# A change to a kernel

A Trainium2 kernel in Tile for eight cores. Each change is traced through the code before it is run; then its result is given, and at the end why.

## The inputs

From the reference program:

~~~python
D_MODEL = 1024
BATCH = 1
SEQ = 512
DEPTH = 1
PLE_DIM = 256
D_CONV = 512
CONV_A_WIDTH = 3
N_HEADS = 4
HEAD_K = 128
HEAD_V = 128
D_DN_K = N_HEADS * HEAD_K
D_DN_V = N_HEADS * HEAD_V
CONV_DN_WIDTH = 3
CHUNK = 64
D_FF = 4 * D_MODEL
EPS = 1e-6
SPLITS = (D_CONV, D_CONV, D_CONV, 2 * D_DN_K + D_DN_V, D_DN_V,
          N_HEADS, N_HEADS, N_HEADS, N_HEADS, D_MODEL, D_MODEL)
D_IN_PROJ = sum(SPLITS)
kernel_name = "hybrid_gated_conv_deltanet_encoder_block"
_drawn_inputs = setup_float32
def setup_float32(seed: int = 0) -> dict:
    key = jax.random.key(0)
    ks = jax.random.split(key, 24)
    L = DEPTH
    f32 = jnp.float32
    def dense(k, fan_in, fan_out):
        return jax.random.normal(k, (L, fan_in, fan_out), f32) * fan_in ** -0.5
    def gain(k, n):
        return 1.0 + 0.02 * jax.random.normal(k, (L, n), f32)
    a_log_f = jnp.log(jax.random.uniform(ks[5], (L, N_HEADS), f32, 1.0, 16.0))
    a_log_b = jnp.log(jax.random.uniform(ks[6], (L, N_HEADS), f32, 1.0, 16.0))
    def dt_bias(k):
        u = jax.random.uniform(k, (L, N_HEADS), f32)
        dt = jnp.exp(u * (jnp.log(0.1) - jnp.log(0.001)) + jnp.log(0.001))
        return dt + jnp.log(-jnp.expm1(-dt))
    return {
        "x": jax.random.normal(ks[0], (BATCH, SEQ, D_MODEL), f32),
        "p": jax.random.normal(ks[1], (DEPTH, BATCH, SEQ, PLE_DIM), f32),
        "g_mix": gain(ks[2], D_MODEL),
        "w_in": dense(ks[3], D_MODEL, D_IN_PROJ),
        "conv_a": jax.random.normal(ks[4], (L, CONV_A_WIDTH, D_CONV), f32) * CONV_A_WIDTH ** -0.5,
        "conv_qkv": jax.random.normal(ks[7], (L, CONV_DN_WIDTH, 2 * D_DN_K + D_DN_V), f32) * CONV_DN_WIDTH ** -0.5,
        "a_log_f": a_log_f,
        "a_log_b": a_log_b,
        "dt_bias_f": dt_bias(ks[8]),
        "dt_bias_b": dt_bias(ks[9]),
        "g_dn_norm": gain(ks[10], HEAD_V),
        "w_a_out": dense(ks[11], D_CONV, D_MODEL),
        "w_dn_out": dense(ks[12], D_DN_V, D_MODEL),
        "w_o": dense(ks[13], D_MODEL, D_MODEL),
        "g_ffn": gain(ks[14], D_MODEL),
        "w_ff1": dense(ks[15], D_MODEL, D_FF),
        "w_ff2": dense(ks[16], D_FF, D_MODEL),
        "g_ple": gain(ks[17], D_MODEL),
        "w_ple_gate": dense(ks[18], D_MODEL, D_MODEL),
        "w_ple_proj": dense(ks[19], PLE_DIM, D_MODEL),
        "g_final": 1.0 + 0.02 * jax.random.normal(ks[20], (D_MODEL,), f32),
    }
def setup_float32(seed=0):
    import zlib
    import numpy as np
    out = dict(_drawn_inputs(seed))
    spreads = {}
    factors = {'g_mix': 2.929,
     'a_log_f': 24.317,
     'g_dn_norm': 35.199,
     'g_ffn': 13.674,
     'g_ple': 200.0,
     'g_final': 25.949,
     'dt_bias_f': 51.32,
     'w_ple_gate': 24.48,
     'p': 8.0,
     'w_ple_proj': 8.0}
    for name, (base, spread) in spreads.items():
        noise = np.random.default_rng([zlib.crc32(name.encode()), seed]).standard_normal(out[name].shape)
        drawn = base * np.exp(spread * noise) if base else spread * noise
        out[name] = __import__('jax').numpy.asarray(drawn.astype(out[name].dtype))
    for name, factor in factors.items():
        out[name] = (out[name] * factor).astype(out[name].dtype)
    return out
def setup_inputs():
    return {k: jnp.asarray(v).astype(jnp.bfloat16) for k, v in setup_float32(0).items()}
~~~

## The kernel

This version passes the check below. Parts that the changes do not touch are left out, as marked.

~~~python
import numpy as np
import ml_dtypes
import concourse.bass as bass
import concourse.tile as tile
from concourse import mybir
BF = mybir.dt.bfloat16
F32 = mybir.dt.float32
F16 = mybir.dt.float16
SYNC = mybir.DependencyInfo(mybir.DependencyClass.Sync, mybir.DependencyReason.DATA)
NOSYNC = mybir.DependencyInfo(mybir.DependencyClass.NoSync, mybir.DependencyReason.DATA)
ACT = mybir.ActivationFunctionType
# ... lines 12 to 17 stand in the diff
        "w_ff1": (None, None, eight),
        "w_ff2": (None, eight, None),
    }
def _tables():
    i = np.arange(128)
    j_, i_ = np.meshgrid(i, i, indexing="ij")
    ident = (j_ == i_).astype(np.float32)
    anti = (j_ + i_ == 127).astype(np.float32)
    incl = (i_ >= j_).astype(np.float32)
    masks = []
    for b in (1, 2, 4, 8, 16, 32, 64):
        same = (j_ // (2 * b)) == (i_ // (2 * b))
        masks.append((same & ((j_ // b) % 2 == 0) & ((i_ // b) % 2 == 1)).astype(np.float32))
    fold = ((j_ % 64) == (i_ % 64)).astype(np.float32)
    low = (j_ > i_).astype(np.float32)
    perms = np.stack([ident, anti], axis=1).astype(ml_dtypes.bfloat16)
    bf = np.stack([incl, low, fold] + masks, axis=1).astype(ml_dtypes.bfloat16)
    return perms, bf
def kernel(tc, ins, outs):
# ... lines 37 to 41 left out
    w_in = ins["w_in"][0].rearrange("(k p) c -> p k c", p=128)
    from contextlib import ExitStack
    with ExitStack() as es:
        sb = es.enter_context(tc.sbuf_pool(name="sb", bufs=1))
        pp = es.enter_context(tc.psum_pool(name="pp", bufs=1))
        def T(name, shape, dt=BF):
            return sb.tile(shape, dt, name=name)
        def TT(name, shape, dt, tag, bufs):
            return sb.tile(shape, dt, name=name, tag=tag, bufs=bufs)
        def PS(shape, dt=F32, tag="ps"):
            return pp.tile(shape, dt, name=tag, tag=tag, bufs={"ps": 4, "pq": 2, "pf": 2}[tag])
# ... lines 53 to 55 left out
        rec_g = T("rec_g", [128, 8, 4, 32])
        rec_o = T("rec_o", [128, 8, 64])
        rec_h = [T(f"rec_h{i}", [128, 8, 2, 64]) for i in range(H_PIECES)]
        rec_f = [T(f"rec_f{i}", [128, 8, len(p), 64]) for i, p in enumerate(F_PIECES)]
# ... lines 60 to 65 left out
        def table(name, after=()):
            p = nc.scalar.preload_act_table_set(name)
            for a in after:
                tc.add_manual_dep(p.ins, a.ins.name, NOSYNC, reason="table order")
            def use(a):
                tc.add_manual_dep(a.ins, p.ins.name, NOSYNC, reason="table order")
                return a
            return use
        with tc.manual_schedule(engines={mybir.EngineType.SP}):
# ... lines 75 to 86 left out
            def keep_warm(n, width):
                for _ in range(n):
                    nc.tensor.matmul(ps_w[:, 0:width], lhsT=warm[:, 0:128], rhs=warm[:, 0:width], start=True, stop=True)
# ... lines 90 to 102 left out
            nc.gpsimd.dma_start(out=rows[40:48, :], in_=ins["g_ple"][0].rearrange("(k c) -> k c", c=128))
            nc.gpsimd.dma_start(out=rows[48:49, :], in_=ins["g_dn_norm"][:, :])
            wq = {}
            w_qkv = TT("w_qkv", [128, 3, 8, 128], BF, "s_q", 1)
            w_bxcz = TT("w_bxcz", [128, 4, 8, 128], BF, "s_b", 1)
            w_ab = T("w_ab", [128, 8, 16])
            cb = T("cb", [128, 10, 128])
            for i, (nm, off) in enumerate((("k", 2048), ("q", 1536), ("v", 2560))):
                wq[nm] = w_qkv[:, i]
                nc.sync.dma_start(out=wq[nm], in_=w_in[:, :, bass.ds(off + hd * 128, 128)])
                if i == 0:
                    nc.sync.dma_start(out=w_ab[:], in_=w_in[:, :, 3584:3600])
                    nc.sync.dma_start(out=cb[:], in_=t_bf[:])
            for i, (nm, off) in enumerate((("b", 0), ("x", 1024), ("c", 512), ("z", 3072))):
                wq[nm] = w_bxcz[:, i]
                nc.sync.dma_start(out=wq[nm], in_=w_in[:, :, bass.ds(off + hd * 128, 128)])
            wg = {}
            w_gate2 = TT("w_gate2", [128, 2, 8, 256], BF, "s_g", 1)
            for i, (nm, off) in enumerate((("ga", 3600), ("gd", 4624))):
                wg[nm] = w_gate2[:, i]
                nc.sync.dma_start(out=wg[nm], in_=w_in[:, :, bass.ds(off + hd * 256, 256)])
            w_a = T("w_a", [128, 4, 1024])
            nc.sync.dma_start(out=w_a[:], in_=ins["w_a_out"][0].rearrange("(k p) c -> p k c", p=128))
            w_d = T("w_d", [128, 4, 1024])
            nc.sync.dma_start(out=w_d[:], in_=ins["w_dn_out"][0].rearrange("(k p) c -> p k c", p=128))
            x_own = T("x_own", [64, 1024])
            p_own = T("p_own", [64, 256])
            for s in range(2):
                st = pid * 32 if s == 0 else 480 - pid * 32
                nc.sync.dma_start(out=x_own[32 * s:32 * s + 32, :], in_=ins["x"][0, bass.ds(st, 32), :])
                nc.sync.dma_start(out=p_own[32 * s:32 * s + 32, :], in_=ins["p"][0, 0, bass.ds(st, 32), :])
            gf = T("gf", [128, 512])
            for s in range(2):
                src = ins["g_final"][512 * s:512 * s + 512]
                nc.sync.dma_start(out=gf[64 * s:64 * s + 64, :], in_=src.unsqueeze(0).to_broadcast([64, 512]))
            w_o = T("w_o", [128, 8, 1024])
            nc.sync.dma_start(out=w_o[:], in_=ins["w_o"][0].rearrange("(k p) c -> p k c", p=128))
        ident = cp[:, 0, :]
        perm = T("perm", [128, 128], F16)
        nc.vector.tensor_copy(perm[:], cp[:, bass.ds(dr, 1), :].rearrange("p o c -> p (o c)"))
        incl, low = cb[:, 0, :], cb[:, 1, :]
# ... lines 144 to 150 stand in the diff
        eps_t = T("eps_t", [128, 1], F32)
        nc.vector.memset(eps_t[:], EPS)
        xT = TT("xT", [128, 8, 512], F16, "s_xT", 1)
# ... lines 154 to 156 left out
        perm_n = T("perm_n", [128, 4, 128], F16)
        ln_exp = []
        def stat(n):
            junk = TT(f"junk{n}", [128, 1024], BF, "f2k", 6)
            if n % 2 == 0:
                nc.scalar.activation(junk[:], x_sb[n], ACT.Square, accum_out=ssq[:, n:n + 1])
# ... lines 163 to 165 left out
        def normalize(hf):
            hs = slice(2 * hf, 2 * hf + 2)
            tab_ln(nc.scalar.activation(lnx[:, hs], ssq[:, hs], ACT.Ln, scale=1.0 / 1024, bias=eps_t[:]))
            ln_exp.append(tab_ln(nc.scalar.activation(rx[:, hs], lnx[:, hs], ACT.Exp, scale=-0.5)))
            for n in (2 * hf, 2 * hf + 1):
                if hf == 0:
                    nc.scalar.activation(perm_n[:, n, :], perm[:], ACT.Copy, scale=rx[:, n:n + 1])
                else:
                    nc.vector.tensor_scalar(out=perm_n[:, n, :], in0=perm[:], scalar1=rx[:, n:n + 1], scalar2=None, op0=ALU.mult)
        def transposes(hf):
            for k in range(8):
                ps = PS([128, 256], tag=("ps", "pf")[k % 2])
                for n in range(2):
                    nc.tensor.matmul(ps[:, 128 * n:128 * n + 128], lhsT=x_sb[2 * hf + n][:, 128 * k:128 * k + 128],
# ... lines 180 to 186 stand in the diff
        ps = PS([128, 36], BF)
        nc.tensor.transpose(ps[:], rows1[:], ident[0:36, 0:36])
        tap2 = T("tap2", [128, 2, 3, 12], F32)
# ... lines 190 to 195 left out
        diag = T("diag", [128, 4, 3, 128], F16)
        for j in range(3):
            nc.vector.tensor_scalar(out=diag[:, 1, j, :], in0=ident, scalar1=taps[:, j, 1:2], scalar2=None, op0=ALU.mult)
        for t in (0, 2):
            for j in range(3):
                nc.gpsimd.tensor_scalar(diag[:, t, j, :], ident, taps[:, j, t:t + 1], None, op0=ALU.mult)
        gm = T("gm", [128, 8], F32)
        ps = PS([128, 8], BF)
        nc.tensor.transpose(ps[:], rows0[:], ident[0:8, 0:8])
        nc.vector.tensor_copy(gm[:], ps[:])
        ps = PS([128, 16])
        nc.tensor.matmul(ps[:], lhsT=ones_b[0:1, :], rhs=sc_row[:], start=True, stop=True)
        sc_all = T("sc_all", [128, 16], F32)
        nc.vector.tensor_copy(sc_all[:], ps[:])
# ... lines 210 to 229 stand in the diff
        nc.gpsimd.tensor_copy(tapa[:, 12:24].rearrange("p (j h) -> p j h", h=4), pc[:, 0:12].rearrange("p (j h) -> p j h", h=4)[:, ::-1, :])
        taps_a = T("taps_a", [128, 3], F32)
# ... lines 232 to 275 stand in the diff
                nc.tensor.matmul(ps_ab[:, n, :], lhsT=xT[:, k, 128 * n:128 * n + 128], rhs=w_ab[:, k, :],
                                 start=(k == 0), stop=(k == 7))
        sp_in = T("sp_in", [128, 2, 4], F32)
        nc.vector.tensor_scalar(out=sp_in[:, 0], in0=ps_ab[:, :, bass.ds(4 * dr + hd + 8, 1)].rearrange("p n o -> p (n o)"),
# ... lines 280 to 285 stand in the diff
        nc.vector.tensor_scalar(out=gpos[:], in0=sp[:, 0:4], scalar1=nega[:], scalar2=6.0e4, op0=ALU.mult, op1=ALU.min)
# ... lines 287 to 305 stand in the diff
        nr2b = T("nr2b", [128, 4], F32)
        NT = T("NT", [128, 4, 128], F16)
        nm_all = TT("nm_all", [128, 7, 4, 128], F16, "big", 1)
        nm = [nm_all[:, l] for l in range(7)]
# ... lines 310 to 344 stand in the diff
                ps = PS([128, 2, 128])
                for n in range(2):
# ... lines 347 to 352 stand in the diff
                    for n in range(2):
                        if g == 0:
                            nc.tensor.matmul(ps[:, n, :], lhsT=ident, rhs=X[g][:, n, :], start=True, stop=False)
                        nc.tensor.matmul(ps[:, n, :], lhsT=P[g][:, n, :], rhs=Y[g][:, n, :], start=(g == 1), stop=True)
                    Xn = TT(f"X{l}{g}", [128, 2, 128], F16, f"X{g}", 2)
                    if g == 0:
                        nc.scalar.activation(Xn[:], ps[:], ACT.Copy)
                    else:
                        nc.vector.tensor_tensor(Xn[:], ps[:], X[g][:], ALU.add)
                    X[g] = Xn
            for g in range(2):
                ps = PS([128, 2, 128])
                for n in range(2):
                    nc.tensor.matmul(ps[:, n, :], lhsT=Y[g][:, n, :], rhs=P[g][:, n, :], start=True, stop=True)
# ... lines 367 to 426 stand in the diff
            nc.tensor.matmul(ps[:], lhsT=P[n // 2][:, n % 2, :], rhs=vk[:, n, :], start=True, stop=True)
            if n % 2 == 0:
# ... lines 429 to 442 stand in the diff
                nc.tensor.matmul(ps[:], lhsT=MT[:, n - 1, :], rhs=S[-1][:], start=False, stop=True)
# ... lines 444 to 454 stand in the diff
            for n in (2 * g, 2 * g + 1):
                s = slice(128 * (n % 2), 128 * (n % 2) + 128)
# ... lines 457 to 490 stand in the diff
        cc.wait_inc(cc.sems[1], inc, acquire=[rec_o[:]])
        tab_ln2 = table("natural_log_exp_and_others", exp_tanh)
# ... lines 493 to 507 stand in the diff
            eng(t[:, :, 32:64], rec_e[:, 1:8:2, m, ::-1])
            return t
        def act_copy(o, i):
            return nc.scalar.activation(o, i, ACT.Copy)
        zg = T("zg", [128, 4, 64])
# ... lines 513 to 522 stand in the diff
            nc.tensor.transpose(ps[:, k, :], p_own[:, 128 * k:128 * k + 128], ident[0:64, 0:64])
        nc.vector.tensor_copy(pT[:], ps[:])
        osq = T("osq", [128, 256])
        nc.scalar.activation(osq[:], os_[:].rearrange("p h c -> p (h c)"), ACT.Square)
        ps = PS([128, 256])
        nc.tensor.matmul(ps[:], lhsT=ones_b[:], rhs=osq[:], start=True, stop=True)
# ... lines 529 to 535 stand in the diff
        nc.vector.tensor_tensor(yd[:], oz[:], ro[:].rearrange("p (h c) -> p h c", h=4), ALU.mult)
        ya = unpack("ya", 0, nc.vector.tensor_copy)
        sg = T("sg", [128, 2, 8, 64])
# ... lines 539 to 549 stand in the diff
            for mm in range(4):
                m = 4 * g + mm
                for k in range(4):
                    nc.tensor.matmul(ps[:, mm, :], lhsT=w_a[:, k, 128 * m:128 * m + 128], rhs=ya[:, k, :], start=(k == 0), stop=(k == 3))
            nc.vector.tensor_tensor(ma[:, 4 * g:4 * g + 4], ps[:], sg[:, 0, 4 * g:4 * g + 4], ALU.mult)
        md = TT("md", [128, 8, 64], F32, "f2k", 6)
        mg = T("mg", [128, 8, 64])
        for g in range(4):
            ps = PS([128, 2, 64])
            gs = slice(2 * g, 2 * g + 2)
# ... lines 560 to 563 left out
            nc.vector.tensor_tensor(md[:, gs], ps[:], sg[:, 1, gs], ALU.mult)
            nc.vector.tensor_tensor(mg[:, gs], md[:, gs], ma[:, gs], ALU.add)
        h1 = T("h1", [128, 8, 64], F32)
        hsq = T("hsq", [128, 8, 2, 64])
        for g in range(H_PIECES):
            gs = slice(2 * g, 2 * g + 2)
            ps = PS([128, 2, 64], tag=("pq", "pf")[g % 2])
            for mm in range(2):
                m = 2 * g + mm
                nc.tensor.matmul(ps[:, mm, :], lhsT=x_own[:, 128 * m:128 * m + 128], rhs=ident[0:64, 0:64], start=True, stop=False)
                for k in range(8):
                    nc.tensor.matmul(ps[:, mm, :], lhsT=w_o[:, k, 128 * m:128 * m + 128], rhs=mg[:, k, :], start=False, stop=(k == 7))
# ... lines 576 to 584 stand in the diff
            nc.tensor.matmul(ps[:, 0:64], lhsT=ones_b[:], rhs=hsq[:, k, 0, :], start=(k == 0), stop=(k == 7))
        for k in range(8):
            nc.tensor.matmul(ps[:, 64:65], lhsT=hsq[:, k].rearrange("p a c -> p (a c)"), rhs=ones_b[:, 0:1], start=(k == 0), stop=(k == 7))
        rh = T("rh", [128, 65], F32)
        nc.vector.tensor_scalar(out=rh[:], in0=ps[:], scalar1=1.0 / 1024, scalar2=EPS, op0=ALU.mult, op1=ALU.add)
        h1r = T("h1r", [128, 8, 64])
        nc.vector.tensor_tensor(h1r[:], h1[:], rh[:, 0:64].unsqueeze(1).to_broadcast([128, 8, 64]), ALU.mult)
        r2c = T("r2c", [128, 1], F32)
        nc.vector.reciprocal(r2c[:], rh[:, 64:65])
        rh4 = T("rh4", [128, 1], F32)
        nc.vector.scalar_tensor_tensor(out=rh4[:], in0=rh[:, 64:65], scalar=4.0 * EPS, in1=rh[:, 64:65], op0=ALU.mult, op1=ALU.mult)
        ps_f = [PS([128, 512], tag="ps") for m in range(4)]
        def ffn1(g):
            for m in range(4):
                for kk in range(2):
                    k = 2 * g + kk
                    nc.tensor.matmul(ps_f[m][:], lhsT=w_1[:, k, 128 * m:128 * m + 128], rhs=rec_h[g][:, :, kk, :],
# ... lines 602 to 604 left out
        w_2 = TT("w_2", [128, 4, 1024], BF, "s_x", 1)
        load_after(w_2, ins["w_ff2"][0], last_h)
        w_gt = []
        for i, tag in enumerate(("s_xT", "s_g")):
            t = TT(f"w_g{i}", [128, 4, 1024], BF, tag, 1)
            load_after(t, ins["w_ple_gate"][0, 512 * i:512 * i + 512], last_h)
            w_gt.append(t)
        fa = TT("fa", [128, 4, 512], BF, "big", 1)
        for m in range(4):
            r = TT(f"fr{m}", [128, 512], F32, "f2k", 6)
# ... lines 615 to 620 left out
            else:
                nc.scalar.activation(fa[:, m, :], r[:], ACT.Square)
# ... lines 623 to 628 left out
        for d, m in order:
# ... lines 630 to 632 left out
            if m == 3:
                i, j = piece_of[d]
                src = psd[d][:].rearrange("p (s c) -> p s c", c=64)
# ... lines 636 to 648 left out
        ps = PS([128, 512], tag="ps")
# ... lines 650 to 665 left out
        def gate(i):
# ... lines 667 to 706 left out
        for c in range(2):
            cs = slice(256 * c, 256 * c + 256)
# ... lines 709 to 716 left out
        ps = PS([128, 2])
# ... lines 718 to 725 left out
        for c in range(2):
            cs = slice(256 * c, 256 * c + 256)
# ... lines 728 to 730 left out
        for c in range(2):
            for h in range(2):
                for s in range(2):
                    col = slice(512 * h + 256 * c, 512 * h + 256 * c + 256)
                    if s == 0:
                        dst = out[0, 0:256, col].rearrange("(R r) c -> r R c", r=32)
                        src = rec_y[c][64 * h:64 * h + 32, :, :]
                    else:
                        dst = out[0, 256:512, col].rearrange("(R r) c -> r R c", r=32)
                        src = rec_y[c][64 * h + 32:64 * h + 64, ::-1, :]
                    (nc.sync, nc.scalar, nc.gpsimd, nc.sync)[2 * h + s].dma_start(out=dst, in_=src)
~~~

## The check

Each version is built for the chip and then run in the instruction-level simulator with its race detector on. The run must end, and the outputs must be finite and agree with the reference within bounds. A version can fail by a data race, a semaphore race, a deadlock, NaN or inf, wrong values, a read of memory that it has not written, or a refusal by the build. The simulator fills memory that was never written with NaN and refuses most reads of bytes that still belong to an earlier tile. Tile gives a tile its slot at its first write; tiles of one tag take their slots in the order in which the code first writes them, while other ready work may be reordered; a deadlock over slots is found when the kernel is built.

## Change 1, to the kernel above

~~~diff
--- before.py
+++ after.py
@@ -12,6 +12,7 @@
 ALU = mybir.AluOpType
 GROUPS = [list(range(8))]
 EPS = 1e-6
+FILL = (500, 900, 260, 700, 500, 450, 250, 400, 300, 300, 300)
 def input_shard_spec():
     eight = ("core_a", "core_b", "hbm")
     return {
@@ -144,7 +145,9 @@
         fold_f = T("fold_f", [128, 128], F32)
         nc.gpsimd.tensor_copy(fold_f[:], cb[:, 2, :])
         ones_b = T("ones_b", [128, 128])
-        nc.gpsimd.memset(ones_b[:], 1.0)
+        nc.vector.memset(ones_b[:], 1.0)
+        one_t = T("one_t", [128, 1], F32)
+        nc.vector.memset(one_t[:], 1.0)
         half = T("half", [128, 8], F32)
         nc.vector.memset(half[:, 0:4], 0.5)
         nc.vector.memset(half[:, 4:8], -0.5)
@@ -180,7 +183,7 @@
                                      rhs=perm_n[:, 2 * hf + n, :], start=True, stop=True)
                 keep_warm(1, 256)
                 dst = xT[:, k, 256 * hf:256 * hf + 256]
-                if k in (1, 4, 7):
+                if k in ((1, 3, 5, 7) if hf == 0 else (1, 3, 5)):
                     ln_exp.append(nc.scalar.activation(dst, ps[:], ACT.Copy, scale=gm[:, k:k + 1]))
                 else:
                     nc.vector.tensor_scalar(out=dst, in0=ps[:], scalar1=gm[:, k:k + 1], scalar2=None, op0=ALU.mult)
@@ -210,20 +213,28 @@
         sc2 = T("sc2", [128, 2], F32)
         nc.vector.tensor_copy(sc2[:], sc_all[:, bass.ds(4 * dr + hd, 2, 8)])
         dtb = sc2[:, 1:2]
-        keep_warm(14, 512)
+        keep_warm(9, 512)
         for n in range(4):
             stat(n)
         normalize(0)
-        transposes(0)
         normalize(1)
         nega = T("nega", [128, 1], F32)
         ln_exp.append(tab_ln(nc.scalar.activation(nega[:], sc2[:, 0:1], ACT.Exp)))
+        pe_order = tc.manual_schedule(engines={mybir.EngineType.PE})
+        pe_order.__enter__()
+        transposes(0)
         transposes(1)
         tab_sp = table("softplus", ln_exp)
+        def split(name, src, n):
+            hi = T(name + "_hi", [128, n])
+            nc.vector.tensor_copy(hi[:], src)
+            lo = T(name + "_lo", [128, n])
+            nc.vector.tensor_tensor(lo[:], src, hi[:], ALU.subtract)
+            return hi, lo
         ps = PS([128, 64], BF, tag="pq")
         nc.tensor.transpose(ps[:], rows[:], ident[0:64, 0:64])
         pc = T("pc", [128, 64], F32)
-        nc.scalar.activation(pc[:], ps[:], ACT.Copy)
+        nc.vector.tensor_copy(pc[:], ps[:])
         g_ffn, g_ple, g_dn = pc[:, 32:40], pc[:, 40:48], pc[:, 48:49]
         tapa = T("tapa", [128, 24], F32)
         nc.gpsimd.tensor_copy(tapa[:, 0:12], pc[:, 0:12])
@@ -232,44 +243,43 @@
         nc.gpsimd.tensor_copy(taps_a[:], tapa[:, bass.ds(dr * 12 + hd, 3, 4)])
         for j in range(3):
             nc.gpsimd.tensor_scalar(diag[:, 3, j, :], ident, taps_a[:, j:j + 1], None, op0=ALU.mult)
-        def split(name, src, n):
-            hi = T(name + "_hi", [128, n])
-            nc.vector.tensor_copy(hi[:], src)
-            lo = T(name + "_lo", [128, n])
-            nc.vector.tensor_tensor(lo[:], src, hi[:], ALU.subtract)
-            return hi, lo
-        def rows_of(ps, parts, rhs):
-            for n in range(4):
-                for i, p in enumerate(parts):
-                    nc.tensor.matmul(ps[:, 128 * n:128 * n + 128], lhsT=p[:, n:n + 1].to_broadcast([128, 128]),
-                                     rhs=rhs, start=(i == 0), stop=(i == len(parts) - 1))
-        def proj(w, lo, hi, tag):
-            ps = PS([128, hi - lo], tag=tag)
-            for k in range(8):
-                nc.tensor.matmul(ps[:], lhsT=w[:, k, :], rhs=xT[:, k, lo:hi], start=(k == 0), stop=(k == 7))
-            return ps
-        act = {}
+        jobs = []
+        def fill(ns):
+            while ns > 0 and jobs:
+                try:
+                    ns -= next(jobs[0])
+                except StopIteration:
+                    jobs.pop(0)
+        def matmuls(shape, tag, calls, done, dt=F32):
+            ps = PS(shape, dt, tag=tag)
+            todo = calls(ps)
+            for i, (cols, kw) in enumerate(todo):
+                nc.tensor.matmul(**kw)
+                if i == len(todo) - 1:
+                    done(ps)
+                yield cols * 0.52
+        def proj(w, lo, hi, tag, done):
+            return matmuls([128, hi - lo], tag, lambda ps: [
+                (hi - lo, dict(out=ps[:], lhsT=w[:, k, :], rhs=xT[:, k, lo:hi], start=(k == 0), stop=(k == 7))) for k in range(8)], done)
+        def run(job):
+            for _ in job:
+                pass
+        act, pre = {}, {}
         exp_tanh = []
-        def qkv(nm, t, tag, halves):
-            pre = T(f"pre_{nm}", [128, 514], F16)
-            nc.gpsimd.memset(pre[:, 0:1], 0.0)
-            nc.gpsimd.memset(pre[:, 513:514], 0.0)
-            o = T(f"act_{nm}", [128, 512], F16)
-            act[nm] = o
-            cuts = ((0, 256), (256, 512)) if halves else ((0, 512),)
-            for lo, hi in cuts:
-                ps = proj(wq[nm], lo, hi, tag)
-                if lo == 0:
-                    nc.scalar.activation(pre[:, 1 + lo:1 + hi], ps[:], ACT.Copy)
-                else:
-                    nc.vector.tensor_copy(pre[:, 1 + lo:1 + hi], ps[:])
-            for lo, hi in cuts:
-                pc2 = PS([128, hi - lo], tag=tag)
-                for j in range(3):
-                    nc.tensor.matmul(pc2[:], lhsT=diag[:, t, j, :], rhs=pre[:, lo + j:hi + j], start=(j == 0), stop=(j == 2))
-                th = TT(f"th_{nm}", [128, hi - lo], F32, "th_k" if halves else "f2k", 2 if halves else 6)
-                exp_tanh.append(tab_exp(nc.scalar.activation(th[:], pc2[:], ACT.Tanh)))
-                nc.vector.scalar_tensor_tensor(out=o[:, lo:hi], in0=th[:], scalar=1.0, in1=pc2[:], op0=ALU.add, op1=ALU.mult)
+        for nm_ in ("k", "q", "v"):
+            pre[nm_] = T(f"pre_{nm_}", [128, 514], F16)
+            nc.gpsimd.memset(pre[nm_][:, 0:1], 0.0)
+            nc.gpsimd.memset(pre[nm_][:, 513:514], 0.0)
+            act[nm_] = T(f"act_{nm_}", [128, 512], F16)
+        kT, qT, vT = act["k"], act["q"], act["v"]
+        def conv_silu(nm, t, lo, hi, tag, name, bufs):
+            def done(ps):
+                th = TT(f"th_{nm}", [128, hi - lo], F32, name, bufs)
+                exp_tanh.append(tab_exp(nc.scalar.activation(th[:], ps[:], ACT.Tanh)))
+                nc.vector.scalar_tensor_tensor(out=act[nm][:, lo:hi], in0=th[:], scalar=1.0, in1=ps[:], op0=ALU.add, op1=ALU.mult)
+            return matmuls([128, hi - lo], tag, lambda ps: [
+                (hi - lo, dict(out=ps[:], lhsT=diag[:, t, j, :], rhs=pre[nm][:, lo + j:hi + j], start=(j == 0), stop=(j == 2))) for j in range(3)], done)
+        run(proj(wq["k"], 0, 256, "ps", lambda ps: nc.vector.tensor_copy(pre["k"][:, 1:257], ps[:])))
         ps_ab = PS([128, 4, 16], tag="pq")
         for n in range(4):
             for k in range(8):
@@ -280,6 +290,7 @@
                                 scalar1=dtb, scalar2=None, op0=ALU.add)
         nc.vector.tensor_scalar(out=sp_in[:, 1], in0=ps_ab[:, :, bass.ds(4 * dr + hd, 1)].rearrange("p n o -> p (n o)"),
                                 scalar1=-1.0, scalar2=None, op0=ALU.mult)
+        tab_sp = table("softplus", ln_exp)
         sp = T("sp", [128, 8], F32)
         tab_exp = table("exp_and_others", [tab_sp(nc.scalar.activation(sp[:], sp_in[:].rearrange("p a n -> p (a n)"), ACT.Softplus))])
         gpos = T("gpos", [128, 4], F32)
@@ -287,19 +298,36 @@
         g_low = T("g_low", [128, 4, 128], F16)
         for n in range(4):
             nc.vector.tensor_scalar(out=g_low[:, n, :], in0=low, scalar1=gpos[:, n:n + 1], scalar2=None, op0=ALU.mult)
+        run(proj(wq["k"], 256, 512, "ps", lambda ps: nc.vector.tensor_copy(pre["k"][:, 257:513], ps[:])))
         g16 = T("g16", [128, 4], F16)
         nc.vector.tensor_copy(g16[:], gpos[:])
         beta = T("beta", [128, 4], F32)
         exp_tanh.append(tab_exp(nc.scalar.activation(beta[:], sp[:, 4:8], ACT.Exp, scale=-1.0)))
         nbeta = T("nbeta", [128, 4], F32)
-        nc.vector.tensor_scalar(out=nbeta[:], in0=beta[:], scalar1=-1.0, scalar2=None, op0=ALU.mult)
+        nc.gpsimd.tensor_scalar(nbeta[:], beta[:], -1.0, None, op0=ALU.mult)
+        def evac(nm):
+            def done(ps):
+                nc.scalar.activation(pre[nm][:, 1:513], ps[:], ACT.Copy)
+            return done
+        jobs.append(proj(wq["q"], 0, 512, "pf", evac("q")))
+        fill(FILL[0])
+        run(conv_silu("k", 1, 0, 256, "ps", "th_k", 2))
+        run(conv_silu("k", 1, 256, 512, "ps", "th_k", 2))
         ps_s = PS([128, 4, 128], tag="pq")
         for n in range(4):
             nc.tensor.matmul(ps_s[:, n, :], lhsT=g_low[:, n, :], rhs=incl, start=True, stop=True)
         e_all = T("e_all", [128, 4, 128], BF)
         exp_tanh.append(tab_exp(nc.scalar.activation(e_all[:], ps_s[:], ACT.Exp, scale=-1.0)))
-        qkv("k", 1, "ps", True)
-        kT = act["k"]
+        ps = PS([128, 12], tag="pq")
+        for c, m in enumerate((incl, ones_b[:], low)):
+            nc.tensor.matmul(ps[:, 4 * c:4 * c + 4], lhsT=m, rhs=g16[:], start=True, stop=True)
+        egc = T("egc", [128, 12], F32)
+        exp_tanh.append(tab_exp(nc.scalar.activation(egc[:], ps[:], ACT.Exp, scale=-1.0)))
+        edec = egc[:, 8:12]
+        jobs.append(proj(wq["v"], 0, 512, "pf", evac("v")))
+        jobs.append(conv_silu("q", 0, 0, 512, "pq", "f2k", 6))
+        jobs.append(conv_silu("v", 2, 0, 512, "pq", "f2k", 6))
+        fill(FILL[1])
         ksq = T("ksq", [128, 512])
         k2 = T("k2", [128, 4], F32)
         r2 = T("r2", [128, 4], F32)
@@ -310,35 +338,129 @@
         P, X = [None, None], [None, None]
         for g in range(2):
             cs = slice(256 * g, 256 * g + 256)
+            nc.scalar.activation(ksq[:, cs], kT[:, cs], ACT.Square)
+        ps_kk = []
+        for g in range(2):
+            ps = PS([128, 2, 128])
+            for n in range(2):
+                s = slice(256 * g + 128 * n, 256 * g + 128 * n + 128)
+                nc.tensor.matmul(ps[:, n, :], lhsT=kT[:, s], rhs=kT[:, s], start=True, stop=True)
+            ps_kk.append(ps)
+            fill(FILL[2])
             ns = slice(2 * g, 2 * g + 2)
-            nc.vector.tensor_tensor(ksq[:, cs], kT[:, cs], kT[:, cs], ALU.mult)
             ps = PS([128, 2])
             for n in range(2):
                 nc.tensor.matmul(ps[:, n:n + 1], lhsT=ksq[:, 256 * g + 128 * n:256 * g + 128 * n + 128], rhs=ones_b[:, 0:1], start=True, stop=True)
             nc.vector.tensor_scalar(out=k2[:, ns], in0=ps[:], scalar1=EPS, scalar2=None, op0=ALU.add)
             nc.vector.reciprocal(r2[:, ns], k2[:, ns])
             nc.vector.tensor_tensor(nr2b[:, ns], r2[:, ns], nbeta[:, ns], ALU.mult)
-            ps = PS([128, 2, 128])
-            for n in range(2):
-                s = slice(256 * g + 128 * n, 256 * g + 128 * n + 128)
-                nc.tensor.matmul(ps[:, n, :], lhsT=kT[:, s], rhs=kT[:, s], start=True, stop=True)
             for n in range(2):
                 m = 2 * g + n
-                nc.vector.scalar_tensor_tensor(out=NT[:, m, :], in0=ps[:, n, :], scalar=nr2b[:, m:m + 1],
+                nc.vector.scalar_tensor_tensor(out=NT[:, m, :], in0=ps_kk[g][:, n, :], scalar=nr2b[:, m:m + 1],
                                                in1=e_all[:, m, :], op0=ALU.mult, op1=ALU.mult)
-            for l in range(4):
+            nc.vector.tensor_tensor(nm[0][:, ns], NT[:, ns], cb[:, 3, :].unsqueeze(1).to_broadcast([128, 2, 128]), ALU.mult)
+            P[g] = TT(f"P0{g}", [128, 2, 128], F16, f"P{g}", 2)
+            nc.vector.tensor_tensor(P[g][:], nm[0][:, ns], ident.unsqueeze(1).to_broadcast([128, 2, 128]), ALU.add)
+            nc.vector.tensor_tensor(nm[1][:, ns], NT[:, ns], cb[:, 4, :].unsqueeze(1).to_broadcast([128, 2, 128]), ALU.mult)
+        for l in (2, 3):
+            for g in range(2):
+                ns = slice(2 * g, 2 * g + 2)
                 nc.vector.tensor_tensor(nm[l][:, ns], NT[:, ns], cb[:, 3 + l, :].unsqueeze(1).to_broadcast([128, 2, 128]), ALU.mult)
-                if l == 0:
-                    P[g] = TT(f"P0{g}", [128, 2, 128], F16, f"P{g}", 2)
-                    nc.vector.tensor_tensor(P[g][:], nm[0][:, ns], ident.unsqueeze(1).to_broadcast([128, 2, 128]), ALU.add)
         for l in range(4, 7):
             nc.gpsimd.tensor_tensor(nm[l], NT[:], cb[:, 3 + l, :].unsqueeze(1).to_broadcast([128, 4, 128]), ALU.mult)
+        kn = T("kn", [128, 4], F32)
+        r2d = T("r2d", [128, 4], F32)
+        e_in = T("e_in", [128, 4, 128])
+        nc.gpsimd.tensor_tensor(r2d[:], r2[:], edec, ALU.mult)
+        nc.gpsimd.tensor_tensor(kn[:], k2[:], half[:, 0:4], ALU.pow)
+        nc.gpsimd.tensor_tensor(e_in[:], e_all[:], incl.unsqueeze(1).to_broadcast([128, 4, 128]), ALU.mult)
+        vk = T("vk", [128, 4, 256])
+        kd = T("kd", [128, 4, 128])
+        aT = T("aT", [128, 4, 128], F16)
+        qt = T("qt", [128, 512])
+        def flip(src, n0, done):
+            return matmuls([128, 2, 128], "pq", lambda ps: [
+                (128, dict(out=ps[:, n, :], lhsT=src[:, 128 * (n0 + n):128 * (n0 + n) + 128], rhs=ident, start=True, stop=True)) for n in range(2)], done)
+        def flip_k(n0):
+            ns = slice(n0, n0 + 2)
+            def done(ps):
+                for n in range(2):
+                    nc.scalar.activation(vk[:, n0 + n, 128:256], ps[:, n, :], ACT.Copy, scale=egc[:, n0 + n:n0 + n + 1])
+                nc.vector.tensor_tensor(kd[:, ns], ps[:], r2d[:, ns].unsqueeze(2).to_broadcast([128, 2, 128]), ALU.mult)
+            return flip(kT, n0, done)
+        def flip_v(n0):
+            ns = slice(n0, n0 + 2)
+            def done(ps):
+                nc.vector.tensor_tensor(vk[:, ns, 0:128], ps[:], kn[:, ns].unsqueeze(2).to_broadcast([128, 2, 128]), ALU.mult)
+            return flip(vT, n0, done)
+        def scores(n0):
+            def done(ps):
+                for n in range(2):
+                    nc.vector.scalar_tensor_tensor(out=aT[:, n0 + n, :], in0=ps[:, n, :], scalar=r2[:, n0 + n:n0 + n + 1],
+                                                   in1=e_in[:, n0 + n, :], op0=ALU.mult, op1=ALU.mult)
+            return matmuls([128, 2, 128], "pq", lambda ps: [
+                (128, dict(out=ps[:, n, :], lhsT=kT[:, 128 * (n0 + n):128 * (n0 + n) + 128], rhs=qT[:, 128 * (n0 + n):128 * (n0 + n) + 128],
+                           start=True, stop=True)) for n in range(2)], done)
+        def rows_calls(parts, rhs):
+            return lambda ps: [(128, dict(out=ps[:, 128 * n:128 * n + 128], lhsT=p[:, n:n + 1].to_broadcast([128, 128]), rhs=rhs,
+                                          start=(i == 0), stop=(i == len(parts) - 1))) for n in range(4) for i, p in enumerate(parts)]
+        def decayed_q(ps):
+            egrow = TT("egrow", [128, 512], F32, "f2k", 6)
+            exp_tanh.append(tab_exp(nc.scalar.activation(egrow[:], ps[:], ACT.Exp, scale=-1.0)))
+            nc.gpsimd.tensor_tensor(qt[:], qT[:], egrow[:], ALU.mult)
+        qsq = T("qsq", [128, 512])
+        rq = T("rq", [128, 4], F32)
+        rq_row = T("rq_row", [128, 512], F32)
+        def q_norm(ps):
+            q2 = T("q2", [128, 4], F32)
+            nc.vector.tensor_scalar(out=q2[:], in0=ps[:], scalar1=EPS, scalar2=128.0, op0=ALU.add, op1=ALU.mult)
+            nc.gpsimd.tensor_tensor(rq[:], q2[:], half[:, 4:8], ALU.pow)
+        def q_squares():
+            nc.scalar.activation(qsq[:], qT[:], ACT.Square)
+            yield 0
+        def q_row():
+            yield from matmuls([128, 512], "pq", rows_calls(split("rq", rq[:], 4), ident),
+                               lambda ps: nc.scalar.activation(rq_row[:], ps[:], ACT.Copy))
+        snd_e = T("snd_e", [128, 8, 2, 32])
+        def slot(m):
+            return snd_e[:, :, m, :]
+        def v32(ap):
+            return ap.rearrange("p (j c) -> p j c", c=32)
+        def TE(name, n, dt=F32):
+            return TT(name, [128, n], dt, "te", 5)
+        bsb = TE("bsb", 257)
+        csb = TE("csb", 256)
+        bx = T("bx", [128, 258])
+        nc.gpsimd.memset(bx[:, 0:1], 0.0)
+        def z_done(ps):
+            zt = TE("zt", 256)
+            exp_tanh.append(tab_exp(nc.scalar.activation(zt[:], ps[:], ACT.Tanh, scale=0.5)))
+            nc.vector.scalar_tensor_tensor(out=slot(1), in0=v32(zt[:]), scalar=1.0, in1=v32(ps[:]), op0=ALU.add, op1=ALU.mult)
+        jobs += [
+            flip_k(0), flip_k(2),
+            proj(wq["b"], 0, 257, "pf", lambda ps: nc.scalar.activation(bsb[:], ps[:], ACT.Copy)),
+            q_squares(),
+            scores(0), scores(2),
+            proj(wq["x"], 0, 257, "pf", lambda ps: nc.vector.tensor_tensor(bx[:, 1:258], ps[:], bsb[:], ALU.mult)),
+            flip_v(0), flip_v(2),
+            matmuls([128, 4], "pq", lambda ps: [(64, dict(out=ps[:, n:n + 1], lhsT=qsq[:, 128 * n:128 * n + 128], rhs=ones_b[:, 0:1],
+                                                          start=True, stop=True)) for n in range(4)], q_norm),
+            matmuls([128, 512], "pq", rows_calls((g16,), incl), decayed_q),
+            proj(wq["c"], 0, 256, "pf", lambda ps: nc.scalar.activation(csb[:], ps[:], ACT.Copy)),
+            proj(wq["z"], 0, 256, "pf", z_done),
+            matmuls([128, 256], "pq", lambda ps: [(256, dict(out=ps[:], lhsT=diag[:, 3, j, :], rhs=bx[:, j:j + 256],
+                                                             start=(j == 0), stop=(j == 2))) for j in range(3)],
+                    lambda ps: nc.vector.tensor_tensor(slot(0), v32(ps[:]), v32(csb[:]), ALU.mult)),
+            q_row(),
+        ]
+        fill(FILL[3])
         for g in range(2):
             ps = PS([128, 2, 128])
             for n in range(2):
                 nc.tensor.matmul(ps[:, n, :], lhsT=P[g][:, n, :], rhs=ident, start=True, stop=True)
             X[g] = TT(f"X0{g}", [128, 2, 128], F16, f"X{g}", 2)
             nc.scalar.activation(X[g][:], ps[:], ACT.Copy)
+        fill(FILL[4])
         for l in range(1, 7):
             Y = [None, None]
             for g in range(2):
@@ -347,6 +469,7 @@
                     nc.tensor.matmul(ps[:, n, :], lhsT=nm[l][:, 2 * g + n, :], rhs=X[g][:, n, :], start=True, stop=True)
                 Y[g] = TT(f"Y{l}{g}", [128, 2, 128], F16, f"Y{g}", 2)
                 nc.scalar.activation(Y[g][:], ps[:], ACT.Copy)
+            fill(FILL[5])
             if l < 6:
                 for g in range(2):
                     ps = PS([128, 2, 128])
@@ -367,60 +490,7 @@
                 Pn = TT(f"P{l}{g}", [128, 2, 128], F16, f"P{g}", 2)
                 nc.vector.tensor_tensor(Pn[:], ps[:], P[g][:], ALU.add)
                 P[g] = Pn
-        ps = PS([128, 12], tag="pq")
-        for c, m in enumerate((incl, ones_b[:], low)):
-            nc.tensor.matmul(ps[:, 4 * c:4 * c + 4], lhsT=m, rhs=g16[:], start=True, stop=True)
-        egc = T("egc", [128, 12], F32)
-        exp_tanh.append(tab_exp(nc.scalar.activation(egc[:], ps[:], ACT.Exp, scale=-1.0)))
-        edec = egc[:, 8:12]
-        r2d = T("r2d", [128, 4], F32)
-        nc.gpsimd.tensor_tensor(r2d[:], r2[:], edec, ALU.mult)
-        kn = T("kn", [128, 4], F32)
-        nc.gpsimd.tensor_tensor(kn[:], k2[:], half[:, 0:4], ALU.pow)
-        qkv("v", 2, "pq", False)
-        vT = act["v"]
-        vk = T("vk", [128, 4, 256])
-        kd = T("kd", [128, 4, 128])
-        ps = PS([128, 4, 128], tag="pq")
-        for n in range(4):
-            nc.tensor.matmul(ps[:, n, :], lhsT=vT[:, 128 * n:128 * n + 128], rhs=ident, start=True, stop=True)
-        nc.vector.tensor_tensor(vk[:, :, 0:128], ps[:], kn[:].unsqueeze(2).to_broadcast([128, 4, 128]), ALU.mult)
-        ps = PS([128, 4, 128], tag="pq")
-        for n in range(4):
-            nc.tensor.matmul(ps[:, n, :], lhsT=kT[:, 128 * n:128 * n + 128], rhs=ident, start=True, stop=True)
-        nc.vector.tensor_tensor(vk[:, :, 128:256], ps[:], egc[:, 0:4].unsqueeze(2).to_broadcast([128, 4, 128]), ALU.mult)
-        nc.vector.tensor_tensor(kd[:], ps[:], r2d[:].unsqueeze(2).to_broadcast([128, 4, 128]), ALU.mult)
-        qkv("q", 0, "pf", False)
-        qT = act["q"]
-        e_in = T("e_in", [128, 4, 128])
-        nc.gpsimd.tensor_tensor(e_in[:], e_all[:], incl.unsqueeze(1).to_broadcast([128, 4, 128]), ALU.mult)
-        ps = PS([128, 512], tag="pq")
-        for n in range(4):
-            s = slice(128 * n, 128 * n + 128)
-            nc.tensor.matmul(ps[:, s], lhsT=kT[:, s], rhs=qT[:, s], start=True, stop=True)
-        aT = T("aT", [128, 4, 128], F16)
-        for n in range(4):
-            nc.vector.scalar_tensor_tensor(out=aT[:, n, :], in0=ps[:, 128 * n:128 * n + 128], scalar=r2[:, n:n + 1],
-                                           in1=e_in[:, n, :], op0=ALU.mult, op1=ALU.mult)
-        ps = PS([128, 512], tag="pq")
-        rows_of(ps, (g16,), incl)
-        egrow = TT("egrow", [128, 512], F32, "f2k", 6)
-        exp_tanh.append(tab_exp(nc.scalar.activation(egrow[:], ps[:], ACT.Exp, scale=-1.0)))
-        qt = T("qt", [128, 512])
-        nc.gpsimd.tensor_tensor(qt[:], qT[:], egrow[:], ALU.mult)
-        qsq = T("qsq", [128, 512])
-        nc.vector.tensor_tensor(qsq[:], qT[:], qT[:], ALU.mult)
-        ps = PS([128, 4], tag="pq")
-        for n in range(4):
-            nc.tensor.matmul(ps[:, n:n + 1], lhsT=qsq[:, 128 * n:128 * n + 128], rhs=ones_b[:, 0:1], start=True, stop=True)
-        q2 = T("q2", [128, 4], F32)
-        nc.vector.tensor_scalar(out=q2[:], in0=ps[:], scalar1=EPS, scalar2=128.0, op0=ALU.add, op1=ALU.mult)
-        rq = T("rq", [128, 4], F32)
-        nc.gpsimd.tensor_tensor(rq[:], q2[:], half[:, 4:8], ALU.pow)
-        ps = PS([128, 512], tag="pq")
-        rows_of(ps, split("rq", rq[:], 4), ident)
-        rq_row = TT("rq_row", [128, 512], F32, "f2k", 6)
-        nc.scalar.activation(rq_row[:], ps[:], ACT.Copy)
+            fill(FILL[6])
         UW = T("UW", [128, 4, 256])
         for n in range(4):
             ps = PS([128, 256])
@@ -429,14 +499,10 @@
                 nc.scalar.activation(UW[:, n, :], ps[:], ACT.Copy, scale=beta[:, n:n + 1])
             else:
                 nc.vector.tensor_scalar(out=UW[:, n, :], in0=ps[:], scalar1=beta[:, n:n + 1], scalar2=None, op0=ALU.mult)
+        fill(FILL[7])
         MT = T("MT", [128, 2, 128])
-        for n in (1, 2):
-            ps = PS([128, 128])
-            nc.tensor.matmul(ps[:], lhsT=UW[:, n, 128:256], rhs=kd[:, n, :], start=True, stop=True)
-            nc.vector.scalar_tensor_tensor(out=MT[:, n - 1, :], in0=ident, scalar=egc[:, 4 + n:5 + n], in1=ps[:],
-                                           op0=ALU.mult, op1=ALU.subtract)
         S = []
-        for n in range(3):
+        def state(n):
             ps = PS([128, 128])
             nc.tensor.matmul(ps[:], lhsT=kd[:, n, :], rhs=UW[:, n, 0:128], start=True, stop=(n == 0))
             if n:
@@ -444,11 +510,22 @@
             s_ = T(f"S{n}", [128, 128])
             exp_tanh.append(nc.scalar.activation(s_[:], ps[:], ACT.Copy))
             S.append(s_)
-        ps = PS([128, 3, 128], tag="pq")
+        state(0)
+        for n in (1, 2):
+            ps = PS([128, 128])
+            nc.tensor.matmul(ps[:], lhsT=UW[:, n, 128:256], rhs=kd[:, n, :], start=True, stop=True)
+            nc.vector.scalar_tensor_tensor(out=MT[:, n - 1, :], in0=ident, scalar=egc[:, 4 + n:5 + n], in1=ps[:],
+                                           op0=ALU.mult, op1=ALU.subtract)
+        fill(FILL[8])
+        ps = PS([128, 3, 128])
         for n in (1, 2, 3):
             nc.tensor.matmul(ps[:, n - 1, :], lhsT=UW[:, n, 128:256], rhs=aT[:, n, :], start=True, stop=True)
         qe = T("qe", [128, 3, 128])
         nc.vector.tensor_tensor(qe[:], qt[:, 128:512].rearrange("p (n c) -> p n c", c=128), ps[:], ALU.subtract)
+        state(1)
+        fill(FILL[9])
+        state(2)
+        fill(FILL[10])
         snd_o = T("snd_o", [128, 8, 64])
         for g in range(2):
             ps_o = PS([128, 256])
@@ -457,34 +534,11 @@
                 nc.tensor.matmul(ps_o[:, s], lhsT=UW[:, n, 0:128], rhs=aT[:, n, :], start=True, stop=(n == 0))
                 if n:
                     nc.tensor.matmul(ps_o[:, s], lhsT=S[n - 1][:], rhs=qe[:, n - 1, :], start=False, stop=True)
+            if g == 0:
+                fill(1.0e6)
             dst = snd_o[:, :, 0:32] if g == 0 else snd_o[:, ::-1, 32:64]
             nc.vector.tensor_tensor(dst, ps_o[:].rearrange("p (j c) -> p j c", c=32),
                                     rq_row[:, 256 * g:256 * g + 256].rearrange("p (j c) -> p j c", c=32), ALU.mult)
-        snd_e = T("snd_e", [128, 8, 2, 32])
-        def slot(m):
-            return snd_e[:, :, m, :]
-        def v32(ap):
-            return ap.rearrange("p (j c) -> p j c", c=32)
-        def TE(name, n, dt=F32):
-            return TT(name, [128, n], dt, "te", 5)
-        ps_b = proj(wq["b"], 0, 257, "pf")
-        bsb = TE("bsb", 257)
-        nc.scalar.activation(bsb[:], ps_b[:], ACT.Copy)
-        ps_x = proj(wq["x"], 0, 257, "pf")
-        bx = T("bx", [128, 258])
-        nc.gpsimd.memset(bx[:, 0:1], 0.0)
-        nc.vector.tensor_tensor(bx[:, 1:258], ps_x[:], bsb[:], ALU.mult)
-        ps_c = proj(wq["c"], 0, 256, "pf")
-        csb = TE("csb", 256)
-        nc.scalar.activation(csb[:], ps_c[:], ACT.Copy)
-        ps = PS([128, 256], tag="pf")
-        for j in range(3):
-            nc.tensor.matmul(ps[:], lhsT=diag[:, 3, j, :], rhs=bx[:, j:j + 256], start=(j == 0), stop=(j == 2))
-        nc.vector.tensor_tensor(slot(0), v32(ps[:]), v32(csb[:]), ALU.mult)
-        ps_z = proj(wq["z"], 0, 256, "pf")
-        zt = TE("zt", 256)
-        exp_tanh.append(tab_exp(nc.scalar.activation(zt[:], ps_z[:], ACT.Tanh, scale=0.5)))
-        nc.vector.scalar_tensor_tensor(out=slot(1), in0=v32(zt[:]), scalar=1.0, in1=v32(ps_z[:]), op0=ALU.add, op1=ALU.mult)
         inc = cc.remote_dma_broadcast_einops(rec_e[:], snd_e[:], remote_sem=cc.sems[0], rearrange="R p S m c -> S p R m c")
         cc.wait_inc(cc.sems[0], inc, acquire=[rec_e[:]])
         inc = cc.remote_dma_broadcast_einops(rec_o[:], snd_o[:], remote_sem=cc.sems[1], rearrange="R p S c -> S p R c")
@@ -493,15 +547,18 @@
         snd_g = T("snd_g", [128, 8, 4, 32])
         gate_exp = []
         for i, (nm_, c) in enumerate((("ga", 0), ("ga", 1), ("gd", 0), ("gd", 1))):
-            ps = proj(wg[nm_][:, :, 128 * c:128 * c + 128], 0, 256, "pf")
-            ge = TE(f"ge{i}", 256)
-            gate_exp.append(tab_ln2(nc.scalar.activation(ge[:], ps[:], ACT.Exp, scale=-1.0)))
-            gq = TE(f"gq{i}", 256)
-            nc.vector.tensor_scalar(out=gq[:], in0=ge[:], scalar1=1.0e30, scalar2=1.0, op0=ALU.min, op1=ALU.add)
-            with nc.allow_low_precision(reason="a gate in (0, 1), rounded once"):
-                nc.vector.reciprocal(snd_g[:, :, i, :], v32(gq[:]))
+            def gate_done(ps):
+                gv = TE(f"gv{i}", 256)
+                nc.vector.tensor_scalar(out=gv[:], in0=ps[:], scalar1=-80.0, scalar2=None, op0=ALU.max)
+                gu = TE(f"gu{i}", 256)
+                tab_ln2(nc.scalar.activation(gu[:], gv[:], ACT.Exp, scale=-1.0))
+                gl = TE(f"gl{i}", 256)
+                tab_ln2(nc.scalar.activation(gl[:], gu[:], ACT.Ln, bias=one_t[:]))
+                gate_exp.append(tab_ln2(nc.scalar.activation(snd_g[:, :, i, :], v32(gl[:]), ACT.Exp, scale=-1.0)))
+            run(proj(wg[nm_][:, :, 128 * c:128 * c + 128], 0, 256, "pf", gate_done))
         inc = cc.remote_dma_broadcast_einops(rec_g[:], snd_g[:], remote_sem=cc.sems[2], rearrange="R p S m c -> S p R m c")
         cc.wait_inc(cc.sems[2], inc, acquire=[rec_g[:]])
+        pe_order.__exit__(None, None, None)
         def unpack(name, m, eng):
             t = T(name, [128, 4, 64])
             eng(t[:, :, 0:32], rec_e[:, 0:8:2, m, :])
@@ -513,10 +570,14 @@
         nc.vector.tensor_scalar(out=zg[:, :, 0:32], in0=rec_e[:, 0:8:2, 1, :], scalar1=g_dn, scalar2=0.5, op0=ALU.mult, op1=ALU.mult)
         nc.vector.tensor_scalar(out=zg[:, :, 32:64], in0=rec_e[:, 1:8:2, 1, ::-1], scalar1=g_dn, scalar2=0.5, op0=ALU.mult, op1=ALU.mult)
         os_ = T("os_", [128, 4, 64], F32)
-        nc.vector.tensor_tensor(os_[:], rec_o[:, 0:8:2, :], rec_o[:, 1:8:2, ::-1], ALU.add)
+        got_o = nc.vector.tensor_tensor(os_[:], rec_o[:, 0:8:2, :], rec_o[:, 1:8:2, ::-1], ALU.add)
         def load_after(tile_, src, dep):
             d = nc.sync.dma_start(out=tile_[:], in_=src.rearrange("(k p) c -> p k c", p=128))
             tc.add_manual_dep(d.ins, dep.ins.name, SYNC, reason="keep the queues free for the exchange")
+        w_1 = TT("w_1", [128, 8, 512], BF, "s_b", 1)
+        load_after(w_1, ins["w_ff1"][0], got_o)
+        w_p = TT("w_p", [128, 2, 1024], BF, "s_q", 1)
+        load_after(w_p, ins["w_ple_proj"][0], got_o)
         pT = T("pT", [128, 2, 64])
         ps = PS([128, 2, 64], BF, tag="pf")
         for k in range(2):
@@ -529,7 +590,7 @@
         lno = TT("lno", [128, 256], F32, "te", 5)
         tab_ln2(nc.scalar.activation(lno[:], ps[:], ACT.Ln, scale=1.0 / 128, bias=eps_t[:]))
         ro = TT("ro", [128, 256], F32, "te", 5)
-        tab_th = table("exp_and_others", gate_exp + [tab_ln2(nc.scalar.activation(ro[:], lno[:], ACT.Exp, scale=-0.5))])
+        gate_exp.append(tab_ln2(nc.scalar.activation(ro[:], lno[:], ACT.Exp, scale=-0.5)))
         oz = TT("oz", [128, 4, 64], F32, "te", 5)
         nc.vector.tensor_tensor(oz[:], os_[:], zg[:], ALU.mult)
         yd = T("yd", [128, 4, 64])
@@ -539,11 +600,7 @@
         for a in range(2):
             for c in range(2):
                 nc.gpsimd.tensor_copy(sg[:, a, c:8:2, 0:32], rec_g[:, 0:8:2, 2 * a + c, :])
-                got_g = act_copy(sg[:, a, c:8:2, 32:64], rec_g[:, 1:8:2, 2 * a + c, ::-1])
-        w_1 = TT("w_1", [128, 8, 512], BF, "s_b", 1)
-        load_after(w_1, ins["w_ff1"][0], got_g)
-        w_p = TT("w_p", [128, 2, 1024], BF, "s_q", 1)
-        load_after(w_p, ins["w_ple_proj"][0], got_g)
+                act_copy(sg[:, a, c:8:2, 32:64], rec_g[:, 1:8:2, 2 * a + c, ::-1])
         ma = TT("ma", [128, 8, 64], F32, "f2k", 6)
         for g in range(2):
             ps = PS([128, 4, 64], tag="pf")
@@ -576,9 +633,10 @@
             s = T(f"snd_h{g}", [128, 2, 64])
             last_h = nc.vector.tensor_tensor(s[:], ps[:], g_ffn[:, gs].unsqueeze(2).to_broadcast([128, 2, 64]), ALU.mult)
             nc.scalar.activation(h1[:, gs, :], ps[:], ACT.Copy)
-            nc.scalar.activation(hsq[:, gs], ps[:].unsqueeze(2).to_broadcast([128, 2, 2, 64]), ACT.Square)
+            gate_exp.append(nc.scalar.activation(hsq[:, gs], ps[:].unsqueeze(2).to_broadcast([128, 2, 2, 64]), ACT.Square))
             inc = cc.remote_dma_broadcast_einops(rec_h[g][:], s[:], remote_sem=sem_h[g], repeat="R p k c -> S p R k c")
             cc.wait_inc(sem_h[g], inc, acquire=[rec_h[g][:]])
+        tab_th = table("exp_and_others", gate_exp)
         es.enter_context(tc.manual_schedule(engines={mybir.EngineType.PE}))
         ps = PS([128, 65], tag="pf")
         for k in range(8):
~~~

### Trace

1. Inventory of the diff, in order.
- `FILL`: eleven budgets in ns.
- `ones_b` memset moves to the Vector engine; new `one_t` [128,1] F32.
- `transposes`: different split of evacuations between ScalarE and VectorE.
- `keep_warm(9, 512)`; both `normalize` calls come first; a PE manual schedule is entered; a softplus table preload; `split` moves up; `pc` is evacuated by VectorE.
- `qkv`, `rows_of` and the old `proj` become generators (`matmuls`, `proj`, `conv_silu`) with a list `jobs` drained by `fill`. Tags "ps", "pq", "pf".
- A second softplus preload; the k projection in two halves; `nbeta` on GpSimd; the q job and `FILL[0]`; k convolution; `egc` moved up; v and conv jobs; `FILL[1]`.
- `ksq` on ScalarE; `ps_kk`; `FILL[2]` per g; masks re-ordered; generators for `vk`, `kd`, `aT`, `qt`, `rq_row`, `snd_e`; `FILL[3]`, `FILL[4]`.
- `FILL[5]` and `FILL[6]` in the level loop; the old straight-line writes of `vk`, `kd`, `aT`, `qt`, `rq_row` removed.
- `FILL[7]` after `UW`; `state` split; `FILL[8..10]`; a final `fill(1.0e6)`; the `snd_e` block removed.
- Gates through Exp, Ln, Exp (`gv`, `gu`, `gl`, tag "te"); PE schedule exit; `got_o` replaces `got_g`; `tab_th` later.

2. Small items. `one_t` is written by `nc.vector.memset(one_t[:], 1.0)` before its use as a bias. `nbeta` and `pow` on GpSimd touch SBUF only. `gate_done` uses `i` late, but `run(proj(...))` executes it inside the same trip, so `i` is right. Writing `snd_g` by an activation leaves no low-precision reciprocal behind. These close.

3. PSUM slots with PE in program order. In the `ps_kk` loop the "ps" tiles are kk0, k2-0, kk1, k2-1: four, the tag's count. The kk tiles are read by the `NT` instruction, whose inputs `nr2b` and `e_all` come from PE work already issued. The next "ps" tile therefore waits only for VectorE. At most one job is open at a time, so it holds one "pq" or "pf" slot; after the jobs begin, the main code takes "pq" only for `ps_s` and the [128,12] tile, while the open job is the q projection in "pf". No cycle is visible there.

4. "te" with five slots: `bsb`, `csb`, `zt`, `gv0`, `gu0`, then `gl0` takes the slot of `bsb`, whose reader `bx` was issued earlier in the drained jobs. No wait turns backwards.

5. Softplus preload twice: the first has no user. Both wait for the same `ln_exp`, and the printed lines do not bind the first one before `tab_exp`. Could it land after the exp table is loaded? It becomes ready with the second and is earlier in the code, so the likely place is harmless. A weak suspicion only.

6. The main question: with the old straight-line writes removed, is each of `vk`, `kd`, `aT`, `qt` written before its reader is traced? Dependencies follow code order, and code order now depends on how far `fill` gets. Each step is `ns -= next(jobs[0])` while `ns > 0`, and a matmul yields `cols * 0.52`; `done` runs at a job's last matmul.
Costs per matmul: 512 columns 266.24; 257 columns 133.64; 128 columns 66.56; 64 entered as cost 33.28.
Job order: q proj (8), v proj (8), conv q (3), conv v (3), flip_k(0), flip_k(2) (2 each), b (8), q_squares (0 ns), scores(0), scores(2), x (8), flip_v(0), flip_v(2), q squares sum (4), g16 rows (4), c, z, conv a, q_row.

7. Fills before the level loop.
- `FILL[0]`=500: 2 matmuls (532), q 2/8.
- `FILL[1]`=900: 3 give 798.7, so 4; q 6/8.
- `FILL[2]`=260 twice: 1 each; q 8/8, `evac("q")` runs.
- `FILL[3]`=700: 3; v 3/8.
- `FILL[4]`=500: 2; v 5/8.

8. The loop `for l in range(1, 7)`, each trip 450 then 250.
- l=1: 2 then 1; v 8/8.
- l=2: 2 then 1; conv q finished.
- l=3: 2 then 1; conv v finished.
- l=4: flip_k(0) 133.12, flip_k(2) 266.24, b twice 533.52; b 2/8. Then 2 more; b 4/8.
- l=5: 3 give 400.92, so 4; b 8/8. Then q_squares, scores(0), scores(2): 266.24, finished.
- l=6: 4; x 4/8. Then 2; x 6/8.
Loop ends with flip_v(0) and flip_v(2) not started.

9. The reader comes next: `UW = T("UW", [128, 4, 256])` and `nc.tensor.matmul(ps[:], lhsT=P[n // 2][:, n % 2, :], rhs=vk[:, n, :], ...)`, all four n, with `fill(FILL[7])` only after that loop. `vk[:, n, :]` is 256 columns. Columns 128:256 were written by `flip_k`. Columns 0:128 are written only by `nc.vector.tensor_tensor(vk[:, ns, 0:128], ...)` inside `flip_v`, and the removed block held the only other writer. `vk` is a one-time tile of its own tag, so no earlier version supplies those bytes. Could the scheduler move the write ahead? Traced after the read, it is a write-after-read and must follow the matmul. Nothing closes the suspicion.

10. Check of the arithmetic by totals: flip_v(2) ends at 5857.3 + 266.2 + 1069.1 + 266.2 + 1069.1 + 266.2 ≈ 8794 ns; executed up to `UW` is 5857.3 + 266.2 + 1069.1 + 266.2 + 6×133.64 ≈ 8261. Short by about 533: two x matmuls and four flips, in agreement.

11. Remaining readers. `FILL[7]`=400: x 2, flip_v(0) 2, total 400.4; stop. `FILL[8]`=300: flip_v(2) 133.12, four at 33.28 to 266.24, one row matmul to 332.8. Then `qe` reads `qt[:, 128:512]`, whose only writer is `decayed_q`, run at the fourth row matmul. So `qt` is also read with no write before it. `aT` and `kd` are in time. `rq_row` is read after `fill(1.0e6)` and is in time.

12. Weighing. The forecast failure is a read of unwritten bytes: `vk[:, :, 0:128]` by the `UW` matmuls, and `qt` by `qe`. Both are fixed by the order in which the code is traced, so they hold on every schedule. NaN would be the further effect of the same read, which makes that label the nearest rival. The table preload of step 5 is only possible and ranks behind.

Verdict before the run: it reads memory that it has not written, or goes out of bounds (chance of passing: 4 in 100).

### Result

The version read memory that it had not written, or went out of bounds.

~~~text
concourse.bass_interp.WorkerFailure: Worker process crashed during simulation: 1 (exit code 1), 2 (exit code 1), 3 (exit code 1), 4 (exit code 1), 5 (exit code 1), 6 (exit code 1), 7 (exit code 1), 8 (exit code 1)
Worker 1 raised RuntimeError: Attempt to read data for sbuf tensor vk_524 (id: 91) accessed memory that's partially uninitialized
(The other workers' errors are in this exception's `raised`, and on stderr.)
~~~

## Trying a fix

Steps 9 and 11 found it. The message's `vk_524` is `vk`, partially unwritten because `vk[:, ns, 0:128]` waits in the two `flip_v` jobs when `UW` reads it; id 91 and worker numbers 1 to 8 add nothing. Step 11's `qt` slip is mended too.

~~~diff
--- before.py
+++ after.py
@@ -438,13 +438,12 @@
             nc.vector.scalar_tensor_tensor(out=slot(1), in0=v32(zt[:]), scalar=1.0, in1=v32(ps[:]), op0=ALU.add, op1=ALU.mult)
         jobs += [
-            flip_k(0), flip_k(2),
+            flip_k(0), flip_k(2), flip_v(0), flip_v(2),
             proj(wq["b"], 0, 257, "pf", lambda ps: nc.scalar.activation(bsb[:], ps[:], ACT.Copy)),
             q_squares(),
             scores(0), scores(2),
+            matmuls([128, 512], "pq", rows_calls((g16,), incl), decayed_q),
             proj(wq["x"], 0, 257, "pf", lambda ps: nc.vector.tensor_tensor(bx[:, 1:258], ps[:], bsb[:], ALU.mult)),
-            flip_v(0), flip_v(2),
             matmuls([128, 4], "pq", lambda ps: [(64, dict(out=ps[:, n:n + 1], lhsT=qsq[:, 128 * n:128 * n + 128], rhs=ones_b[:, 0:1],
                                                           start=True, stop=True)) for n in range(4)], q_norm),
-            matmuls([128, 512], "pq", rows_calls((g16,), incl), decayed_q),
             proj(wq["c"], 0, 256, "pf", lambda ps: nc.scalar.activation(csb[:], ps[:], ACT.Copy)),
             proj(wq["z"], 0, 256, "pf", z_done),
~~~

In trip 4 both `flip_v` jobs finish; trip 6 finishes the scores and the `g16` rows, so `vk`, `kd`, `aT` and `qt` are written before `UW`. `bsb` still precedes `bx`, and `q_norm` precedes `q_row`. No tile or slot is added, and one job is open at a time. The risk left is a fault that the crash hid, such as the idle softplus preload of step 5 or wrong values from the new gates. Chance of passing: 84 in 100.

The patched version passed the check.

The run confirms that with `flip_v` and the `g16` rows queued earlier, no unwritten byte is read; it was not run on a chip. It does not test the two moves separately. The patch cures the fault by order alone: it writes no explicit wait, but each read is now issued after its write and so is made to wait for it. It keeps the queued jobs. It gives up x matmuls as filler before `UW`: two of eight are issued there instead of six. The cure still depends on `FILL`; a forced drain before `UW` and before `qe` would not.

## Why change 1 failed

The deciding rule is the order of issue: a read is made to wait only for writes issued before it. It comes from the dependencies, which follow the order in which the code issues instructions. Before the change, straight-line writes of `vk` and `qt` stood ahead of their readers and needed no budget. A chip would be harmed too (not run): the order of the instructions is the same there, so the matmul would take whatever those SBUF bytes hold.

The trace in hindsight. Steps 6 to 9 decided it, and step 10's total agrees on recount: 533.52 short, two x matmuls and four flips. Step 1 lists the first softplus preload among the changes, though that line is unchanged and only the second is new. The first result confirms the `vk` read; its message names nothing about step 11's `qt`, which the run did not reach. That step's count holds: after `FILL[8]` one of four row matmuls is issued. In the patched version all four are issued in trip 6, before `UW`, so it lacks this fault. Step 5's unused softplus preload stands in the patched version, which settles it for the simulator run only. Step 5's "likely place" was a guess.

To carry over. When straight-line writes become queued jobs drained by a time budget, add up the budgets to each reader and check that every job that writes bytes it reads has issued those writes there, or that a drain forces them.
